# A change to a kernel

A Trainium2 kernel in raw Bass. Each change is traced through the code before it is run; then its result is given, and at the end why.

## The inputs

From the reference program:

~~~python
D_MODEL = 1024
BATCH = 1
SEQ = 256
DEPTH = 2
PLE_DIM = 256
HEAD_DIM = 128
MIX_WIDTH = D_MODEL
N_HEADS_A = MIX_WIDTH // (2 * HEAD_DIM)
A_QK_DIM = HEAD_DIM // 2
A_V_DIM = HEAD_DIM
N_HEADS_B = MIX_WIDTH // (2 * HEAD_DIM)
N_HEADS_C = MIX_WIDTH // HEAD_DIM
ROPE_THETA = 500000.0
ROPE_FRACTION = 4
QBLK = 128
DILATED_PATTERNS = ((128, 1), (512, 4), (2048, 16))
FORGET_BIAS_INIT = 2.0
RMS_EPS = 1e-6
N_EVEN = (DEPTH + 1) // 2
N_ODD = DEPTH // 2
A_QK_WIDTH = N_HEADS_A * 2 * A_QK_DIM
A_V_WIDTH = N_HEADS_A * A_V_DIM
B_WIDTH = N_HEADS_B * HEAD_DIM
EVEN_IN = 2 * A_QK_WIDTH + A_V_WIDTH + 3 * B_WIDTH + N_HEADS_B + MIX_WIDTH
ODD_IN = 4 * MIX_WIDTH
GRID_W = 64
CTX_LEN = 256
HEAD_DIM_2 = 64
A_HEADS = (D_MODEL // HEAD_DIM_2) // 2
A_KV_HEADS = 2
A_WIDTH = A_HEADS * HEAD_DIM_2
B_HEADS = (D_MODEL // HEAD_DIM_2) // 2
B_WIDTH_2 = B_HEADS * HEAD_DIM_2
DECAY_LORA = 64
ICLR_LORA = 64
GATE_LORA = 128
C_HEADS = D_MODEL // HEAD_DIM_2
C_KV_HEADS = 4
def setup_inputs(seed=0):
    out = dict(first_inputs(seed))
    for name, value in second_inputs(seed + 1).items():
        if name != "x":
            out[name + "_2"] = value
    return out
def setup_inputs(seed=0):
    import zlib
    import numpy as np
    out = dict(_drawn_inputs(seed))
    spreads = {}
    factors = {'norm_g': 4.308,
     'b_forget': 64.0,
     'qn_a': 8.0,
     'kn_a': 8.0,
     'qn_b': 8.0,
     'kn_b': 8.0,
     'lam_q1': 8.0,
     'lam_q2': 2.767,
     'subln_g': 8.0,
     'qn_c': 8.0,
     'kn_c': 8.0,
     'b_mod_2': 11.476,
     'q_gain_2': 64.0,
     'k_gain_2': 64.0,
     'rwkv_w2_2': 5.659,
     'rwkv_a0_2': 3.381,
     'rwkv_a2_2': 2.744,
     'rwkv_k_k_2': 64.0,
     'rwkv_k_a_2': 59.576,
     'rwkv_gn_w_2': 64.0,
     'rwkv_gn_b_2': 64.0,
     'sink_2': 177.449,
     'ctx_2': 5.187,
     'c_ctx_2': 5.608,
     'ffn_in_2': 4.73,
     'ffn_out_2': 4.756,
     'rwkv_r_k_2': 8.0,
     'odd_w_in_2': 8.0,
     'odd_w_out_2': 8.0}
    for name, (base, spread) in spreads.items():
        noise = np.random.default_rng([zlib.crc32(name.encode()), seed]).standard_normal(out[name].shape)
        drawn = base * np.exp(spread * noise) if base else spread * noise
        out[name] = __import__('jax').numpy.asarray(drawn.astype(out[name].dtype))
    for name, factor in factors.items():
        out[name] = (out[name] * factor).astype(out[name].dtype)
    return out
~~~

## The kernel

This version passes the check below. Parts that the changes do not touch are left out, as marked.

~~~python
from contextlib import ExitStack
import numpy as np
import concourse.bass as bass
from concourse import mybir
ALU = mybir.AluOpType
ACT = mybir.ActivationFunctionType
F32 = mybir.dt.float32
F32R = mybir.dt.float32r
I32 = mybir.dt.int32
AX_X = mybir.AxisListType.X
P = 128
D = 1024
KC = D // P
SEQ = 256
CTX = 256
TOK = SEQ + CTX
COLS = 256
TILE = KC * COLS
RING = 3
BANKS = 8
SPLITS = 2
D_FF = 2816
FFC = D_FF // P
C = 64
# ... lines 25 to 29 left out
MOD_TILES = 9 * D // COLS
LEVELS = 6
class Unit:
    def __init__(self, scores, parts, outs, dst, bufs, mask=None, sink=None, pad=None, minus=False):
        self.scores, self.parts, self.outs, self.dst, self.bufs = scores, parts, outs, dst, bufs
# ... lines 35 to 123 left out
def columns(widths):
    at, out = 0, {}
# ... lines 126 to 129 left out
def schedule(s):
# ... lines 131 to 170 left out
    s["finish_modulation"](0)
    s["barrier"]()
    s["norm"]("split", (0, 0), TOK, summed=False)
# ... lines 174 to 180 stand in the diff
    s["barrier"]()
    s["qk"]("q_g", 0, 4, TOK, "q_gain", 64, 0.125, "pair")
    s["qk"]("k_g", 0, 1, TOK, "k_gain", 64, 1.0, "pair")
# ... lines 184 to 187 left out
    s["features"]("w_in_r", 0, 8, TOK, "shift", chunks=15)
# ... lines 189 to 198 left out
    s["features"]("w_out_2e", 0, 4, TOK, "x_mod", src="o2", mod=(0, 5))
    s["barrier"]()
    s["norm"]("split", (0, 6), TOK)
    s["ffn"](0, 1, TOK)
    s["finish_modulation"](1)
    s["barrier"]()
    s["norm"]("split", (1, 0), TOK)
# ... lines 206 to 212 stand in the diff
    s["qk"]("q_w", 0, 8, TOK, None, 64, 0.125, "pair_w")
    s["qk"]("q_w", 8, 2, TOK, None, 64, 1.0, "pair_w")
    s["barrier"]()
    s["attend"]("window")
    s["barrier"]()
    s["features"]("w_out_2o", 0, 4, SEQ, "x_mod", src="o2", mod=(1, 5))
    s["barrier"]()
    s["norm"]("split", (1, 6), SEQ)
# ... lines 221 to 224 left out
class Modulation:
    def __init__(self):
        self.taken, self.limit = 0, MOD_TILES
    def take(self):
        if self.taken >= self.limit:
            return None
        self.taken += 1
        return self.taken - 1
# ... lines 233 to 237 left out
FF_OUT_PARTS = [(0, 8), (8, 8), (16, 6)]
def weight_order():
    order = []
    side = Modulation()
    def beside():
        if (t := side.take()) is not None:
            order.append(("w_mod", t // MOD_TILES, t % MOD_TILES))
# ... lines 245 to 248 left out
    def tokens(name, tile0, tiles, tok, dst, col, half=None):
# ... lines 250 to 271 left out
    names = ("start rope_tables norm forget barrier qk attend subln gate_z load_two load_window "
# ... lines 273 to 276 left out
class Half:
    def __init__(self, kind, tile, m, k0, nk, c):
        self.kind, self.tile, self.m, self.k0, self.nk, self.c = kind, tile, m, k0, nk, c
def ffn_halves(order, n):
    halves = []
    for at, (name, which, j) in enumerate(order):
        if name == "ffn_in" and which == n:
            kind, j = ("gate", j) if j < FF_IN_PAIRS else ("up", j - FF_IN_PAIRS)
            halves += [Half(kind, at, m, 0, KC, 2 * j + m) for m in range(2)]
        elif name == "ffn_out" and which == n:
# ... lines 287 to 292 stand in the diff
    def next(self):
        self.n += 1
        return (self.n - 1) % BANKS, (self.n - 1) // BANKS
class Tally:
    def __init__(self):
        self.seen = {}
    def __call__(self, name, more):
        before = self.seen.get(name, 0)
        self.seen[name] = before + more
        return before
def build(nc, ins, out):
    order = weight_order()
    with ExitStack() as ctx:
        def sb(name, shape, dt=F32, stack=ctx):
            return stack.enter_context(nc.sbuf_tensor(name, shape, dt))
        sems = {}
        def sem(name):
            if name not in sems:
                sems[name] = ctx.enter_context(nc.semaphore(name))
            return sems[name]
        psum = [ctx.enter_context(nc.psum_tensor(f"bank{b}", [P, 512], F32)) for b in range(BANKS)]
        bank_full = [sem(f"bank_full{b}") for b in range(BANKS)]
        bank_free = [sem(f"bank_free{b}") for b in range(BANKS)]
        slot_loaded = [sem(f"slot_loaded{r}") for r in range(RING)]
        x = sb("x", [P, KC, TOK])
        with ExitStack() as own:
            hn = sb("hn", [P, KC, TOK], F32, own)
        w_hi = sb("w_hi", [P, SPLITS, KC, P], F32R)
        w_lo = sb("w_lo", [P, SPLITS, KC, P], F32R)
# ... lines 322 to 325 left out
        par = sb("par", [P, par_n])
        modv = sb("modv", [P, 2, 9, KC, 2])
        c_silu = sb("c_silu", [P, 2, D])
        rstd = sb("rstd", [P, TOK])
        tmp = sb("tmp", [P, TOK])
        sq2 = sb("sq2", [P, 2, TOK])
        rs2 = sb("rs2", [P, 2, TOK])
        ms2 = sb("ms2", [P, 2, TOK])
# ... lines 334 to 339 stand in the diff
        def param(name, k=0, n=1):
            a, _ = par_at[name]
            return par[:, a + k:a + k + n]
        ident, ones, blk = const("ident"), const("ones"), const("blk")
        def phase(name, shapes, stack=None):
            if stack is not None:
                return {n: sb(f"{name}_{n}", s, dt, stack) for n, (s, dt) in shapes.items()}
# ... lines 347 to 352 stand in the diff
            "const": f(one_n), "small": f(s1_n), "pos_i": ([P, SEQ], I32), "pos": f(SEQ),
            "rope": f(4, SEQ), "turn": f(SEQ),
            "q": f(16, SEQ), "v": f(2, D), "z": f(KC, SEQ), "o": f(KC, SEQ), "cum": f(3, SEQ),
            "s": f(2, 512), "p": f(3, 512), "pT": f(2, 512)})
        two_at, two_n = columns({n: CONST_WIDTH[n] for n in CONST_GROUPS["two"]})
        s2_at, s2_n = columns(SMALL_TWO)
        with ExitStack() as stack:
# ... lines 360 to 373 stand in the diff
        mod_tiles = [n for n, (name, _, _) in enumerate(order) if name == "w_mod"]
        halves_of = [ffn_halves(order, n) for n in range(4)]
        def split_half(n):
            if n < SPLITS:
# ... lines 378 to 383 stand in the diff
        def pick(tensor, at, name):
            a, b = at[name]
# ... lines 386 to 396 left out
        DEST = {"q_a": ph1["q"][:, 0:8, :], "q_b": ph1["q"][:, 8:16, :], "q_c": ph1["q"], "z": ph1["z"], "v1": ph1["v"],
# ... lines 398 to 409 left out
        rec_chunks = [ph3["r"][:, m, :] for m in range(4)] + [ph3["k"][:, m, :] for m in range(4)] + \
# ... lines 411 to 488 left out
        def wkv_order():
# ... lines 490 to 503 left out
            for i in range(4):
                ahead = list(prepare(i + 1)) if i < 3 else []
                for k, this in enumerate(advance(i)):
# ... lines 507 to 509 left out
            return slice(h * C, (h + 1) * C)
        def by_parity(h):
            return by_head(4 * (h % 2) + h // 2)
# ... lines 513 to 520 stand in the diff
            return t.rearrange("p (n s w) -> p n s w", s=2, w=1 << lvl)[:, :, parity, :]
        block = ctx.enter_context(nc.Block())
        @block.sync
        def _(sp):
# ... lines 525 to 528 left out
            for n in range(len(order)):
                if n >= RING:
                    before = [name == "w_mod" for name, _, _ in order[:n - RING + 1]]
                    if before[-1]:
                        sp.wait_ge(sem("mod_tile_used"), sum(before))
                    else:
                        sp.wait_ge(sem("tile_used"), len(before) - sum(before))
                sp.dma_start(ring[n % RING][:], ins["stream"][n]).then_inc(slot_loaded[n % RING], 16)
        @block.tensor
        def _(pe):
            turns, tally, side = Turns(), Tally(), Modulation()
            tile_no = [0]
# ... lines 541 to 545 left out
                pe.wait_ge(sem("pe_step"), chain[0])
            def take_bank():
                b, use = turns.next()
# ... lines 549 to 560 stand in the diff
                if done_tiles[0]:
                    mm.then_inc(sem("tile_used"), done_tiles[0])
                    done_tiles[0] = 0
            def beside():
                if side.take() is not None:
                    tile_no[0] += 1
# ... lines 567 to 583 left out
            def norm(kind, which, tok, summed):
                if summed:
                    return
                n = tally("squares", KC)
                bank, full = take_bank()
                for kc in range(KC):
                    pe.wait_ge(sem("squares"), n + kc + 1)
                    mm = pe.matmul(bank[:, 0:tok], ones, hn[:, kc, 0:tok], start=kc == 0, stop=kc == KC - 1)
                mm.then_inc(full, 1)
            def wait_normed(kc):
                pe.wait_ge(sem("normed"), tally.seen.get("normed", 0) - KC + kc + 1)
# ... lines 595 to 603 stand in the diff
                        if 2 * j + m >= chunks:
                            continue
                        bank, full = take_bank()
                        for kc in range(KC):
                            if src == "hn":
# ... lines 609 to 614 left out
                    if name != "w_in_a" or tile0 != 2:
# ... lines 616 to 667 left out
            def attend(kind):
# ... lines 669 to 671 left out
                for i in range(n + 3):
                    if i < n:
                        u = us[i]
                        bank, full = take_bank()
                        at = 0
# ... lines 677 to 736 left out
            def ffn(layer, which, tok):
                halves = halves_of[2 * layer + which]
                b_h, b_w = tally("hidden", FFC), tally("w_split", len(halves))
                for n, h in enumerate(halves):
                    pe.wait_ge(sem("w_split"), b_w + n + 1)
# ... lines 742 to 753 left out
                    high, low = split_half(n)
                    for kc in range(h.nk):
                        k = h.k0 + kc
                        if h.kind == "out":
                            hi, lo, last = ph5["h_hi"][:, k, 0:tok], ph5["h_lo"][:, k, 0:tok], k == FFC - 1
                            if h.c == 0:
                                pe.wait_ge(sem("hidden"), b_h + k + 1)
                        else:
                            hi, lo, last = ph5["x_hi"][:, kc, 0:tok], ph5["x_lo"][:, kc, 0:tok], kc == KC - 1
# ... lines 763 to 769 left out
                            mm.then_inc(sem("w_used"), 1)
# ... lines 771 to 806 left out
            def wkv(d):
# ... lines 808 to 810 left out
                pairs, halves = wkv_pairs(d), wkv_halves(d)
# ... lines 812 to 818 left out
                for what, i, *more in wkv_order():
# ... lines 820 to 852 left out
                    else:
# ... lines 854 to 858 left out
                        vt = ph3["vt"]
# ... lines 860 to 920 left out
        def _(act):
            turns, tally = Turns(), Tally()
            stage_no = [0]
            chain = [0]
            def link(ins):
                chain[0] += 1
                ins.then_inc(sem("act_step"), 1)
                act.wait_ge(sem("act_step"), chain[0])
            def full_bank():
                b, use = turns.next()
                act.wait_ge(bank_full[b], use + 1)
                return psum[b], bank_free[b]
            def wait_read(free):
                act.wait_ge(free, (turns.n - 1) // BANKS + 1)
# ... lines 935 to 945 left out
            def rope_tables():
                other_table()
                act.wait_ge(sem("angles"), 4)
                for k in range(4):
                    last = nc.scalar.activation(ph1["rope"][:, k, :], ph1["rope"][:, k, :], ACT.Sin)
                last.then_inc(sem("rope_ready"), 1)
            def features(name, tile0, tiles, tok, dst, src="hn", chunks=None, mod=None):
# ... lines 953 to 958 stand in the diff
                        if c >= chunks:
                            continue
                        if dst == "x_mod":
                            if c == 4:
                                turns.next()
                            b, use = turns.next()
                            act.wait_ge(bank_free[b], use + 1)
# ... lines 966 to 968 left out
                        else:
                            bank, free = full_bank()
                            nc.scalar.activation(DEST[dst][:, c, 0:tok], bank[:, 0:tok],
                                                 ACT.Silu if dst == "z" else ACT.Copy).then_inc(free, 1)
            def tokens(name, tile0, tiles, tok, dst, col, half=None):
                for j in range(tiles):
                    width, c0 = (COLS, (col + j) * COLS) if half is None else (P, 0)
                    for t in range(tok // P):
                        bank, free = full_bank()
                        nc.scalar.activation(DEST[dst][:, t, c0:c0 + width], bank[:, 0:width], ACT.Copy).then_inc(free, 1)
            def forget():
# ... lines 980 to 983 left out
                act.nop().then_inc(free, 1)
# ... lines 985 to 1003 left out
            def square(c, tok):
                if c >= 4:
                    act.wait_ge(sem("square_taken"), taken[0] + c - 3)
                nc.scalar.activation(squares[c % 4][:, 0:tok], x[:, c, 0:tok], ACT.Square).then_inc(sem("squares"), 1)
# ... lines 1008 to 1019 stand in the diff
                    for kc in range(KC):
                        nc.scalar.activation(hn[:, kc, 0:tok], x[:, kc, 0:tok], ACT.Square).then_inc(sem("squares"), 1)
                    turns.next()
# ... lines 1023 to 1030 stand in the diff
                        act.wait_ge(sem("x_scaled"), b + kc + 1)
                        for k in range(tok // SEQ):
                            cols = slice(k * SEQ, (k + 1) * SEQ)
# ... lines 1034 to 1044 stand in the diff
                def square(i):
                    nc.scalar.activation(sq2[:, i % 2, :], steps[i], ACT.Square).then_inc(sem("qk_squares"), 1)
                if gain:
# ... lines 1048 to 1056 left out
            def attend(kind):
# ... lines 1058 to 1061 left out
                for i in range(n + 3):
                    if i < n:
                        u = us[i]
                        b, use = turns.next()
                        act.wait_ge(sem("max_ready"), b_max + i + 1)
                        w = u.width // u.parts
                        for k in range(u.parts):
                            src = (u.bufs["s"][:, i % 2, :] if u.mask is not None else psum[b])[:, k * w:(k + 1) * w]
                            last = nc.scalar.activation(u.bufs["p"][:, i % 3, k * w:(k + 1) * w], src, ACT.Exp,
                                                        bias=stats[:, i % 4, k:k + 1],
                                                        accum_out=stats[:, i % 4, 2 + k:3 + k])
                        if u.sink is not None:
                            nc.scalar.activation(stats[:, i % 4, 3:4], u.sink, ACT.Exp, bias=stats[:, i % 4, 0:1])
                            last = nc.scalar.activation(stats[:, i % 4, 6:7], u.pad, ACT.Exp, bias=stats[:, i % 4, 0:1])
                        if u.mask is None:
                            last.then_inc(bank_free[b], 1)
                            act.wait_ge(bank_free[b], use + 1)
                            act.nop().then_inc(sem("exp_ready"), 1)
                        else:
                            last.then_inc(sem("exp_ready"), 1)
                    if 2 <= i < n + 2:
                        u = us[i - 2]
                        bank, free = full_bank()
                        nc.scalar.activation(u.bufs["pT"][:, (i - 2) % 2, :], bank[:, :], ACT.Copy).then_inc(sem("pT_ready"), 1)
                        act.wait_ge(sem("pT_ready"), tally.seen.get("pT", 0) + i - 1)
                        act.nop().then_inc(free, 1)
                    if i >= 3:
# ... lines 1089 to 1092 left out
                        nc.scalar.activation(u.dst, bank[p0:p0 + dv, 0:k * P].rearrange("p (k t) -> p k t", k=k),
                                             ACT.Copy).then_inc(free, 1)
# ... lines 1095 to 1100 left out
            def embed(layer):
                b = tally("ple_done", KC)
                other_table()
                for c in range(KC):
                    bank, free = full_bank()
                    nc.scalar.activation(hn[:, c, 0:SEQ], bank[:, 0:SEQ], ACT.Copy).then_inc(free, 1)
                    wait_read(free)
                for c in range(KC):
# ... lines 1109 to 1113 left out
                    act.nop().then_inc(sem("ple_gate"), 1)
            def ffn(layer, which, tok):
                halves = halves_of[2 * layer + which]
                b_g, b_p, b_u = tally("gate_ready", FFC), tally("product_ready", FFC), tally("w_used", len(halves) - 1)
                other_table()
                act.wait_ge(sem("normed"), tally.seen["normed"])
                def updated(h):
                    b, use = pair_of[h.c // 2][h.m]
                    act.wait_ge(bank_free[b], use + 1)
                    square(h.c, tok)
                pair_of = {}
                for n, h in enumerate(halves):
# ... lines 1126 to 1142 left out
                    before = halves[n - 1]
# ... lines 1144 to 1153 left out
                    nc.scalar.activation(ph3["lora"][:, k, :], ph3["lora"][:, k, :], func).then_inc(sem("lora_in"), 1)
# ... lines 1155 to 1157 left out
                    nc.scalar.activation(sq2[:, m % 2, :], ph3["kk"][:, m, :], ACT.Square).then_inc(sem("kk_squares"), 1)
# ... lines 1159 to 1182 left out
            def wkv(d):
                b_t1, b_x, b_u, b_s = tally("inner_ready", 4 * 2 * (LEVELS - 1)), tally("chunk_x", 8), tally("chunk_u", 8), \
                    tally("state_ready", 9)
                halves = wkv_halves(d)
# ... lines 1187 to 1228 left out
                act.wait_ge(sem("normed"), tally.seen.get("normed", 0))
# ... lines 1230 to 1241 left out
        def _(dve):
            turns, tally, side = Turns(), Tally(), Modulation()
            stage_no, chain = [0], [0]
            V = nc.vector
            def link(ins):
                chain[0] += 1
                ins.then_inc(sem("dve_step"), 1)
                dve.wait_ge(sem("dve_step"), chain[0])
            def full_bank():
                b, use = turns.next()
                dve.wait_ge(bank_full[b], use + 1)
                return psum[b], bank_free[b]
            def wait_read(free):
                dve.wait_ge(free, (turns.n - 1) // BANKS + 1)
            def modulate(t, parts=range(4)):
                at, layer, j = mod_tiles[t], t // MOD_TILES, t % MOD_TILES
                for part in parts:
                    if part == 0:
                        dve.wait_ge(slot_loaded[at % RING], 16 * (at // RING + 1))
                        if t == 0:
                            dve.wait_ge(sem("c_silu_ready"), 1)
                    w = ring[at % RING][:, part // 2 * D:(part // 2 + 1) * D]
                    dst = modv[:, layer].rearrange("p v k c -> p (v k) c")[:, 2 * j + part // 2, part % 2:part % 2 + 1]
                    link(V.scalar_tensor_tensor(ms2[:].rearrange("p a b -> p (a b)"), w, 1.0, c_silu[:, part % 2, :],
                                                ALU.mult, ALU.mult, accum_out=dst))
                    if part == 3:
                        dve.nop().then_inc(sem("mod_tile_used"), 1)
            def beside():
                if (t := side.take()) is not None:
                    modulate(t)
# ... lines 1272 to 1285 left out
            def rope_tables():
                magic = 1.5 * 2 ** 23
                two_pi = 2 * np.pi
                hi = float(np.float32(6.28125))
                mid = float(np.float32(np.round((two_pi - hi) * 2 ** 20) / 2 ** 20))
                lo = float(two_pi - hi - mid)
                dve.wait_ge(sem("one_in"), 48)
                link(V.tensor_copy(ph1["pos"][:], ph1["pos_i"][:]))
                for k, name in enumerate(("freq_a", "freq_c")):
# ... lines 1295 to 1303 left out
                    V.tensor_scalar(cos, cos, -1.0, float(np.pi / 2), ALU.mult, ALU.add).then_inc(sem("angles"), 2)
                dve.wait_ge(sem("rope_ready"), 1)
            roots = [0]
            def mean(v, tok, scale, eps_value, taken=None):
                if taken is None:
                    bank, free = full_bank()
                else:
                    b, use = taken
                    dve.wait_ge(bank_full[b], use + 1)
                    bank, free = psum[b], bank_free[b]
                link(V.tensor_scalar(v, bank[:, 0:tok], scale, eps_value, ALU.mult, ALU.add))
                dve.nop().then_inc(free, 1)
                dve.nop().then_inc(sem("mean_ready"), 1)
            def refine(r, v):
                roots[0] += 1
                dve.wait_ge(sem("root_ready"), roots[0])
                link(V.tensor_tensor(v, v, r, ALU.mult))
                link(V.scalar_tensor_tensor(v, v, -0.5, r, ALU.mult, ALU.mult))
# ... lines 1322 to 1333 stand in the diff
                summed = kind != "gain" if summed is None else summed
                mean(ms2[:, 0, 0:tok], tok, 1.0 / D, EPS, sums[-1] if summed else None)
# ... lines 1336 to 1363 stand in the diff
                        if c >= chunks:
                            continue
                        if dst == "x":
                            bank, free = full_bank()
                            V.tensor_tensor(x[:, c, 0:tok], bank[:, 0:tok], x[:, c, 0:tok], ALU.add).then_inc(free, 1)
                        elif dst == "x_mod":
                            if c == 4:
# ... lines 1371 to 1387 stand in the diff
                        beside()
            def gated_add(bank, free, layer, v, c, tok):
                parts = [(0, slice(0, SEQ)), (1, slice(SEQ, TOK))][:tok // SEQ]
                for k, cols in parts:
                    last = V.scalar_tensor_tensor(x[:, c, cols], bank[:, cols], modv[:, layer, v, c, k:k + 1],
                                                  x[:, c, cols], ALU.mult, ALU.add)
                last.then_inc(free, 1)
            def tokens(name, tile0, tiles, tok, dst, col, half=None):
# ... lines 1396 to 1412 left out
            def qk(dst, c0, n, tok, gain, dim, scale, rope):
                steps = steps_of(dst, c0, n, tok)
                n = len(steps)
                def chunks(t):
                    return t.rearrange("p (c t) -> p c t", t=tok)
                for i in range(n + 2):
# ... lines 1419 to 1428 left out
                    if i >= 2 and rope:
# ... lines 1430 to 1433 left out
                        V.tensor_tensor(chunks(qq), chunks(qq), cos, ALU.mult).then_inc(free, 1)
                        wait_read(free)
                        link(V.tensor_tensor(qq, qq, tmp[:, :], ALU.add))
            def attend(kind):
# ... lines 1438 to 1440 left out
                for i in range(n + 3):
                    if i < n:
# ... lines 1443 to 1450 left out
                        if u.mask is not None:
                            dve.nop().then_inc(free, 1)
# ... lines 1453 to 1456 left out
                    if 1 <= i < n + 1:
# ... lines 1458 to 1466 left out
                        for k in range(u.parts):
                            pk = u.bufs["p"][:, (i - 1) % 3, k * w:(k + 1) * w]
                            last = V.tensor_scalar(pk, pk, st[:, 4 + k:5 + k], None, ALU.mult)
                        last.then_inc(sem("p_ready"), 1)
# ... lines 1471 to 1483 left out
            def embed(layer):
# ... lines 1485 to 1487 left out
                for c in range(KC):
                    turns.next()
                    dve.wait_ge(sem("ple_gate"), b + c + 1)
                    V.tensor_tensor(hn[:, c, 0:SEQ], hn[:, c, 0:SEQ], sq2[:, c % 2, 0:SEQ], ALU.mult).then_inc(sem("ple_done"), 1)
# ... lines 1492 to 1505 left out
            def ffn(layer, which, tok):
                halves = halves_of[2 * layer + which]
                b_g, b_p, b_h = tally("gate_ready", FFC), tally("product_ready", FFC), tally("hidden_hi", FFC)
                def hidden_low(c):
                    dve.wait_ge(sem("hidden_hi"), b_h + c + 1)
                    V.tensor_tensor(ph5["h_lo"][:, c, 0:tok], ffn_hidden[:, c % 2, 0:tok],
                                    ph5["h_hi"][:, c, 0:tok].bitcast(F32), ALU.subtract).then_inc(sem("hidden"), 1)
                for n, h in enumerate(halves):
                    if SPLITS <= n + 1 < len(halves):
                        split_low(halves, n + 1)
                    before = halves[n - 1] if n else h
# ... lines 1517 to 1524 left out
                    elif h.kind == "up":
# ... lines 1526 to 1530 left out
                        dve.nop().then_inc(free, 1)
                    else:
                        if h.k0 == 0 and h.m == 0:
                            if h.c == 4:
                                sums.append(turns.next())
                            pair = [turns.next(), turns.next()]
                        if h.k0 + h.nk == FFC:
                            b, use = pair[h.m]
                            dve.wait_ge(bank_full[b], use + 1)
# ... lines 1540 to 1545 stand in the diff
                for m in range(4):
                    V.tensor_scalar(ph3["kk"][:, m, :], ph3["k"][:, m, :], param("k_k", m), None, ALU.mult).then_inc(sem("kk_scaled"), 1)
                for m in range(4):
                    mean(ms2[:, m % 2, :], TOK, 1.0, EPS)
                    refine(rs2[:, m % 2, :], ms2[:, m % 2, :])
                    link(V.tensor_tensor(ph3["kk"][:, m, :], ph3["kk"][:, m, :], rs2[:, m % 2, :], ALU.mult))
                    turns.next()
                for t in range(4):
                    turns.next()
            def decays(d):
                def chunks(t):
# ... lines 1557 to 1561 left out
                for m in range(4):
# ... lines 1563 to 1568 left out
                        link(V.tensor_copy(ph3["total"][:, m, :], chunks(inc)[:, :, C - 1]))
                        link(V.tensor_tensor(chunks(exc), ph3["total"][:, m, :].unsqueeze(2).broadcast_to([P, 8, C]),
                                             chunks(inc), ALU.subtract))
                        link(V.tensor_tensor(inc, exc, lw, ALU.add))
                    dve.nop().then_inc(sem("logs"), 1)
# ... lines 1574 to 1576 left out
                    link(V.tensor_copy(ph3["total"][:, m, :], chunks(inc)[:, :, edge]))
                    link(V.tensor_tensor(inc, inc, ph3["r"][:, m, :], ALU.mult))
                    link(V.tensor_tensor(exc, exc, ph3["kk"][:, m, :], ALU.mult))
# ... lines 1580 to 1582 left out
                    link(V.tensor_tensor(a, a, ph3["kk"][:, m, :], ALU.mult))
                    link(V.tensor_tensor(bt, bt, a, ALU.mult))
            def wkv(d):
                st = ph3["state"]
                link(V.memset(st[:, 0], 0.0))
                dve.nop().then_inc(sem("state_ready"), 1)
# ... lines 1589 to 1591 left out
                for what, i, *more in wkv_order():
# ... lines 1593 to 1595 left out
                    elif what == "products":
# ... lines 1597 to 1599 left out
                        if k == 0:
# ... lines 1601 to 1603 left out
                            dve.nop().then_inc(free, 1)
# ... lines 1605 to 1608 left out
                            dve.nop().then_inc(sem("level_ready"), 1)
                        else:
# ... lines 1611 to 1614 left out
                            dve.nop().then_inc(free, 1)
                            if k == 2 and half == 1:
                                dve.nop().then_inc(sem("scores_ready"), 1)
                    elif what == "outer":
# ... lines 1619 to 1626 left out
                        dve.nop().then_inc(free, 1)
                        if lvl < LEVELS - 1:
                            mask_b(half, lvl + 1)
                        dve.nop().then_inc(sem("level_ready"), 1)
                    elif what == "state":
# ... lines 1632 to 1635 left out
                        b3 = bank[:, 0:4 * C].rearrange("p (g c) -> p g c", g=4)
# ... lines 1637 to 1641 left out
                    elif what == "y":
                        n = wkv_pairs(d)[i] * 2 + wkv_halves(d)[more[0]]
                        bank, free = full_bank()
                        b3 = bank[:, 0:4 * C].rearrange("p (g c) -> p g c", g=4)
# ... lines 1646 to 1664 left out
                    V.tensor_tensor(ph3["kk"][:, m, :], bank[:, :], ph3["v"][:, m, :], ALU.mult).then_inc(free, 1)
# ... lines 1666 to 1673 left out
                        link(V.tensor_tensor(y, y, ph3["kk"][:, m - 1, :], ALU.add))
# ... lines 1675 to 1692 left out
def _by_head(order, width=64):
# ... lines 1694 to 1708 left out
    order = weight_order()
# ... lines 1710 to 1771 left out
~~~

## The check

Each version is built for the chip and then run in the instruction-level simulator with its race detector on. The run must end, and the outputs must be finite and agree with the reference within bounds. A version can fail by a data race, a semaphore race, a deadlock, NaN or inf, wrong values, a read of memory that it has not written, or a refusal by the build. The simulator fills memory that was never written with NaN and refuses most reads of bytes that still belong to an earlier tile.

## Change 1, to the kernel above

~~~diff
--- before.py
+++ after.py
@@ -174,7 +174,7 @@
     s["ffn"](0, 0, TOK)
     s["barrier"]()
     s["load_two"]()
-    s["norm"]("mod", (0, 3), TOK)
+    s["norm"]("mixed", (0, 3), TOK)
     s["features"]("w_in_a", 0, 2, TOK, "q_g")
     s["features"]("w_in_a", 2, 1, TOK, "k_g", chunks=1)
     s["tokens"]("w_in_a", 2, 1, TOK, "v_g", 0, half=1)
@@ -206,7 +206,7 @@
     s["ffn"](1, 0, TOK)
     s["barrier"]()
     s["load_window"]()
-    s["norm"]("mod", (1, 3), TOK)
+    s["norm"]("mixed", (1, 3), TOK)
     s["features"]("w_in_w", 0, 5, TOK, "q_w")
     s["tokens"]("w_in_w", 5, 1, TOK, "v_w", 0)
     s["barrier"]()
@@ -287,6 +287,12 @@
             part, j = j
             halves += [Half("out", at, m, *FF_OUT_PARTS[part], 2 * j + m) for m in range(2)]
     return halves
+def feature_halves(order, name, tile0, tiles, chunks):
+    halves = []
+    for j in range(tiles):
+        at = order.index((name, 0, tile0 + j))
+        halves += [Half("feature", at, m, 0, KC, 2 * j + m) for m in range(2) if 2 * j + m < chunks]
+    return halves
 class Turns:
     def __init__(self):
         self.n = 0
@@ -334,6 +340,7 @@
         stats = sb("stats", [P, 4, 8])
         gains = sb("gains", [P, 8])
         lam = sb("lam", [P, 8])
+        keep = sb("keep", [P, 15])
         def const(name):
             a, b = base_at[name]
             return base[:, a:b]
@@ -347,6 +354,7 @@
             with ExitStack() as own:
                 return phase(name, shapes, own)
         f = lambda *s: ([P, *s], F32)
+        parts_of_x, parts_of_w = ([P, KC, TOK], F32R), ([P, SPLITS, KC, P], F32R)
         one_at, one_n = columns({n: CONST_WIDTH[n] for n in CONST_GROUPS["one"]})
         s1_at, s1_n = columns(SMALL_ONE)
         ph1 = phase("one", {
@@ -360,14 +368,17 @@
             common = phase("mix", {"const": f(two_n), "small": f(s2_n), "o": f(KC, TOK)}, stack)
             ph2 = phase("two", {"q": f(4, TOK), "k": f(1, TOK), "v": f(4, P),
                                 "s": f(2, 512), "p": f(3, 512), "pT": f(2, 512)})
-            ph3 = phase("rec", {"r": f(4, TOK), "k": f(4, TOK), "v": f(4, TOK), "kk": f(4, TOK), "g": f(4, TOK),
+            ph3 = phase("rec", {"r": f(4, TOK), "k": f(4, TOK), "v": f(4, TOK), "lora": f(3, TOK), "kk": f(4, TOK), "g": f(4, TOK),
                                 "lw": f(4, TOK), "bt": f(4, TOK), "kt": f(4, TOK), "rt": f(4, TOK),
-                                "vt": f(4, 512), "lora": f(3, TOK), "total": f(4, 8)})
+                                "vt": f(4, 512), "total": f(4, 8)})
+            mixed = [phase("mix_in", {"before": f(15, TOK), "x_hi": parts_of_x, "x_lo": parts_of_x, "w_hi": parts_of_w, "w_lo": parts_of_w})]
             for ph in (ph2, ph3):
                 ph.update(common)
         win_at, win_n = columns({n: CONST_WIDTH[n] for n in CONST_GROUPS["win"]})
         ph4 = phase("win", {"const": f(win_n), "q": f(10, TOK), "v": f(4, 256), "o": f(KC, TOK),
-                            "s": f(2, 512), "p": f(3, 512), "pT": f(2, 512)})
+                            "s": f(2, 512), "p": f(3, 512), "pT": f(2, 512),
+                            "x_hi": parts_of_x, "x_lo": parts_of_x, "w_hi": parts_of_w, "w_lo": parts_of_w})
+        mixed.append(ph4)
         ph5 = phase("ffn", {n: ([P, k, TOK], F32R) for n, k in (("x_hi", KC), ("x_lo", KC), ("h_hi", FFC), ("h_lo", FFC))})
         ffn_gate, ffn_hidden = sq2, rs2
         squares = [sq2[:, 0, :], sq2[:, 1, :], rs2[:, 0, :], rs2[:, 1, :]]
@@ -378,6 +389,9 @@
                 chunks = slice(FFC - 2 * (SPLITS - n), FFC - 2 * (SPLITS - n) + 2)
                 return [ph5[name][:, chunks, :].rearrange("p c (k m) -> p (c k) m", m=P) for name in ("h_hi", "h_lo")]
             return w_hi[:, n % SPLITS], w_lo[:, n % SPLITS]
+        def mixed_half(layer):
+            return lambda n: (mixed[layer]["w_hi"][:, n % SPLITS], mixed[layer]["w_lo"][:, n % SPLITS])
+        BY_PARTS = {("w_in_a", 0): 0, ("w_in_r", 0): 0, ("w_in_w", 0): 1}
         def raw_half(h):
             return ring[h.tile % RING][:].rearrange("p (k c) -> p k c", k=KC)[:, 0:h.nk, h.m * P:(h.m + 1) * P]
         rate_a, y_sum = hn[:, 0:4, :], hn[:, 4:8, :]
@@ -513,8 +527,6 @@
         def by_pair(h):
             return by_head(h // 2)
         eye8 = c2("eye64").unsqueeze(1).broadcast_to([P, 8, C])
-        def heads(t):
-            return t.rearrange("p (h c) -> p h c", h=8)
         def four(t):
             return t.rearrange("p (h c) -> p h c", h=4)
         def blocks(t, lvl, parity):
@@ -549,12 +561,17 @@
                 if use:
                     pe.wait_ge(bank_free[b], use)
                 return psum[b], bank_full[b]
+            done_tiles = [0]
             def take_tile():
                 n = tile_no[0]
                 tile_no[0] += 1
+                if done_tiles[0]:
+                    b, use = (turns.n - 1) % BANKS, (turns.n - 1) // BANKS
+                    pe.wait_ge(bank_full[b], use + 1)
+                    pe.nop().then_inc(sem("tile_used"), done_tiles[0])
+                    done_tiles[0] = 0
                 pe.wait_ge(slot_loaded[n % RING], 16 * (n // RING + 1))
                 return ring[n % RING]
-            done_tiles = [0]
             def release_tile():
                 done_tiles[0] += 1
             def first(mm):
@@ -595,9 +612,35 @@
             def norm_and_count(kind, which, tok, summed=None):
                 norm(kind, which, tok, kind != "gain" if summed is None else summed)
                 tally("normed", KC)
+            def by_parts(halves, layer):
+                b_w = tally("w_split", len(halves))
+                for n, h in enumerate(halves):
+                    ends_tile = h is halves[-1] or halves[n + 1].tile != h.tile
+                    pe.wait_ge(sem("w_split"), b_w + n + 1)
+                    tile_no[0] = h.tile + 1
+                    if ends_tile:
+                        release_tile()
+                    bank, full = take_bank()
+                    high, low = mixed_half(layer)(n)
+                    for kc in range(KC):
+                        wait_normed(kc)
+                        hi, lo = mixed[layer]["x_hi"][:, kc, :], mixed[layer]["x_lo"][:, kc, :]
+                        mm = pe.matmul(bank[:, :], high[:, kc, :], hi, start=kc == 0, stop=False)
+                        if kc == 0:
+                            first(mm)
+                        mm = pe.matmul(bank[:, :], high[:, kc, :], lo, start=False, stop=False)
+                        if kc == 0 and n > 0:
+                            mm.then_inc(sem("w_used"), 1)
+                        mm = pe.matmul(bank[:, :], low[:, kc, :], hi, start=False, stop=kc == KC - 1)
+                    mm.then_inc(full, 1)
+                    if ends_tile:
+                        beside()
             def features(name, tile0, tiles, tok, dst, src="hn", chunks=None, mod=None):
                 a = SRC["o2w"] if name == "w_out_2o" else SRC[src]
                 chunks = 2 * tiles if chunks is None else chunks
+                if (name, tile0) in BY_PARTS:
+                    by_parts(feature_halves(order, name, tile0, tiles, chunks), BY_PARTS[name, tile0])
+                    return
                 for j in range(tiles):
                     w = take_tile()
                     for m in range(2):
@@ -953,6 +996,21 @@
                 chunks = 2 * tiles if chunks is None else chunks
                 if dst == "z":
                     other_table()
+                if (name, tile0) in BY_PARTS:
+                    layer = BY_PARTS[name, tile0]
+                    halves = feature_halves(order, name, tile0, tiles, chunks)
+                    used = tally("w_used", len(halves) - 1)
+                    if name == "w_in_r":
+                        split_high(halves, 0, used, mixed_half(layer), 0)
+                    for n, h in enumerate(halves):
+                        if n + 1 < len(halves):
+                            split_high(halves, n + 1, used, mixed_half(layer), 0)
+                        if dst == "shift":
+                            turns.next()
+                        else:
+                            bank, free = full_bank()
+                            nc.scalar.activation(DEST[dst][:, h.c, :], bank[:, :], ACT.Copy).then_inc(free, 1)
+                    return
                 for j in range(tiles):
                     for m in range(2):
                         c = 2 * j + m
@@ -1008,12 +1066,12 @@
                 if c == KC - 1:
                     taken[0] += 4
             taken = [0]
-            def split_high(halves, n, used):
+            def split_high(halves, n, used, place=split_half, private=SPLITS):
                 h = halves[n]
                 act.wait_ge(slot_loaded[h.tile % RING], 16 * (h.tile // RING + 1))
-                if n >= 2 * SPLITS:
+                if n >= SPLITS + private:
                     act.wait_ge(sem("w_used"), used + n - SPLITS + 1)
-                nc.scalar.activation(split_half(n)[0][:, 0:h.nk, :], raw_half(h), ACT.Copy).then_inc(sem("w_hi_ready"), 1)
+                nc.scalar.activation(place(n)[0][:, 0:h.nk, :], raw_half(h), ACT.Copy).then_inc(sem("w_hi_ready"), 1)
             def norm_stage(kind, which, tok, summed):
                 exp_and_ln()
                 if not summed:
@@ -1023,8 +1081,11 @@
                 if kind == "split":
                     for n in range(SPLITS):
                         split_high(halves_of[2 * which[0] + (which[1] > 0)], n, 0)
+                if kind == "mixed":
+                    name, tiles = (("w_in_a", 2), ("w_in_w", 5))[which[0]]
+                    split_high(feature_halves(order, name, 0, tiles, 2 * tiles), 0, 0, mixed_half(which[0]), 0)
                 root(rstd[:, 0:tok], ms2[:, 0, 0:tok])
-                if kind in ("mod", "split"):
+                if kind in ("split", "mixed"):
                     layer, v = which
                     b = tally("x_scaled", KC)
                     for kc in range(KC):
@@ -1034,11 +1095,9 @@
                             last = nc.scalar.activation(hn[:, kc, cols], hn[:, kc, cols], ACT.Identity,
                                                         scale=modv[:, layer, v + 1, kc, k:k + 1],
                                                         bias=modv[:, layer, v, kc, k:k + 1])
-                        if kind == "mod":
-                            last.then_inc(sem("normed"), 1)
-                        else:
-                            link(last)
-                            nc.scalar.activation(ph5["x_hi"][:, kc, 0:tok], hn[:, kc, 0:tok], ACT.Copy).then_inc(sem("x_hi_ready"), 1)
+                        link(last)
+                        x_hi = (ph5 if kind == "split" else mixed[layer])["x_hi"]
+                        nc.scalar.activation(x_hi[:, kc, 0:tok], hn[:, kc, 0:tok], ACT.Copy).then_inc(sem("x_hi_ready"), 1)
             def qk(dst, c0, n, tok, gain, dim, scale, rope):
                 steps = steps_of(dst, c0, n, tok)
                 exp_and_ln()
@@ -1322,12 +1381,12 @@
                 link(V.scalar_tensor_tensor(r, v, 1.5, r, ALU.add, ALU.mult))
             sums = []
             split_base = [0]
-            def split_low(halves, n):
+            def split_low(halves, n, place=split_half):
                 h = halves[n]
                 if n == 0:
                     split_base[0] = tally("w_hi_ready", len(halves))
                 dve.wait_ge(sem("w_hi_ready"), split_base[0] + n + 1)
-                high, low = split_half(n)
+                high, low = place(n)
                 V.tensor_tensor(low[:, 0:h.nk, :], raw_half(h), high[:, 0:h.nk, :].bitcast(F32),
                                 ALU.subtract).then_inc(sem("w_split"), 1)
             def norm(kind, which, tok, summed=None):
@@ -1336,28 +1395,59 @@
                 if kind == "split":
                     halves = halves_of[2 * which[0] + (which[1] > 0)]
                     split_low(halves, 0)
+                if kind == "mixed":
+                    name, tiles = (("w_in_a", 2), ("w_in_w", 5))[which[0]]
+                    split_low(feature_halves(order, name, 0, tiles, 2 * tiles), 0, mixed_half(which[0]))
                 refine(rstd[:, 0:tok], ms2[:, 0, 0:tok])
-                b_hi = tally("x_hi_ready", KC) if kind == "split" else 0
+                b_hi = tally("x_hi_ready", KC) if kind in ("split", "mixed") else 0
                 def low_part(kc):
                     dve.wait_ge(sem("x_hi_ready"), b_hi + kc + 1)
-                    V.tensor_tensor(ph5["x_lo"][:, kc, 0:tok], hn[:, kc, 0:tok], ph5["x_hi"][:, kc, 0:tok].bitcast(F32),
+                    to = ph5 if kind == "split" else mixed[which[0]]
+                    V.tensor_tensor(to["x_lo"][:, kc, 0:tok], hn[:, kc, 0:tok], to["x_hi"][:, kc, 0:tok].bitcast(F32),
                                     ALU.subtract).then_inc(sem("normed"), 1)
                 for kc in range(KC):
-                    if kind in ("mod", "split"):
+                    if kind in ("split", "mixed"):
                         V.tensor_tensor(hn[:, kc, 0:tok], x[:, kc, 0:tok], rstd[:, 0:tok], ALU.mult).then_inc(sem("x_scaled"), 1)
                         if kind == "split" and kc == 1:
                             split_low(halves, 1)
-                        if kind == "split" and kc >= 2:
+                        if kc >= 2:
                             low_part(kc - 2)
                     else:
                         g = param("norm_g", 8 * which + kc) if kind == "gain" else param("final", kc)
                         V.scalar_tensor_tensor(hn[:, kc, 0:tok], x[:, kc, 0:tok], g, rstd[:, 0:tok],
                                                ALU.mult, ALU.mult).then_inc(sem("normed"), 1)
-                if kind == "split":
+                if kind in ("split", "mixed"):
                     low_part(KC - 2)
                     low_part(KC - 1)
+            def shift(c):
+                bank, free = full_bank()
+                b3 = bank[:, :].rearrange("p (s t) -> p s t", s=2)
+                d3 = rec_chunks[c].rearrange("p (s t) -> p s t", s=2)
+                link(V.tensor_scalar(d3, b3, keep[:, c:c + 1], None, ALU.mult))
+                link(V.scalar_tensor_tensor(d3[:, :, 1:SEQ], b3[:, :, 0:SEQ - 1], param("mu", c),
+                                            d3[:, :, 1:SEQ], ALU.mult, ALU.add))
+                V.scalar_tensor_tensor(d3[:, :, 0:SEQ - 1], b3[:, :, 1:SEQ], param("mu", 15 + c),
+                                       d3[:, :, 0:SEQ - 1], ALU.mult, ALU.add).then_inc(free, 1)
             def features(name, tile0, tiles, tok, dst, src="hn", chunks=None, mod=None):
                 chunks = 2 * tiles if chunks is None else chunks
+                if (name, tile0) in BY_PARTS:
+                    place = mixed_half(BY_PARTS[name, tile0])
+                    halves = feature_halves(order, name, tile0, tiles, chunks)
+                    if name == "w_in_r":
+                        split_low(halves, 0, place)
+                    for n, h in enumerate(halves):
+                        if n + 1 < len(halves):
+                            split_low(halves, n + 1, place)
+                        if dst == "shift":
+                            shift(h.c)
+                        else:
+                            turns.next()
+                        if h.m == 0:
+                            t = side.take()
+                        if t is not None:
+                            alone = h.m == 0 and n + 1 == len(halves)
+                            modulate(t, range(4) if alone else [2 * h.m, 2 * h.m + 1])
+                    return
                 for j in range(tiles):
                     for m in range(2):
                         c = 2 * j + m
@@ -1371,17 +1461,6 @@
                                 sums.append(turns.next())
                             bank, free = full_bank()
                             gated_add(bank, free, mod[0], mod[1], c, tok)
-                        elif dst == "shift":
-                            bank, free = full_bank()
-                            b3 = bank[:, :].rearrange("p (s t) -> p s t", s=2)
-                            d3 = rec_chunks[c].rearrange("p (s t) -> p s t", s=2)
-                            link(V.tensor_tensor(gains[:, 6:7], param("mu", c), param("mu", 15 + c), ALU.add))
-                            link(V.tensor_scalar(gains[:, 6:7], gains[:, 6:7], -1.0, 1.0, ALU.mult, ALU.add))
-                            link(V.tensor_scalar(d3, b3, gains[:, 6:7], None, ALU.mult))
-                            link(V.scalar_tensor_tensor(d3[:, :, 1:SEQ], b3[:, :, 0:SEQ - 1], param("mu", c),
-                                                        d3[:, :, 1:SEQ], ALU.mult, ALU.add))
-                            V.scalar_tensor_tensor(d3[:, :, 0:SEQ - 1], b3[:, :, 1:SEQ], param("mu", 15 + c),
-                                                   d3[:, :, 0:SEQ - 1], ALU.mult, ALU.add).then_inc(free, 1)
                         else:
                             turns.next()
                     if name != "w_in_a" or tile0 != 2:
@@ -1540,6 +1619,8 @@
                             gated_add(psum[b], bank_free[b], layer, 2 if which == 0 else 8, h.c, tok)
             def load_two():
                 dve.wait_ge(sem("two_in"), 32)
+                link(V.tensor_tensor(keep[:], param("mu", 0, 15), param("mu", 15, 15), ALU.add))
+                link(V.tensor_scalar(keep[:], keep[:], -1.0, 1.0, ALU.mult, ALU.add))
             def load_window():
                 dve.wait_ge(sem("window_in"), 16)
             def rwkv_features():
~~~

### Trace

**1. The hunks.**
- Schedule: both `"mod"` norms become `"mixed"`.
- `feature_halves`: builds `Half` items from `order.index((name, 0, tile0 + j))`.
- `keep`: a new [P, 15] SBUF tensor, 60 bytes per partition.
- Phases: `lora` moves behind `v` in `ph3`. A new overlay `mix_in` appears. `ph4` gains x and w parts.
- `mixed_half` and `BY_PARTS` are added, `heads` is removed.
- PE: `take_tile` may wait `bank_full` and increment `tile_used` by a nop. `by_parts` is new.
- ACT: a split loop in `features`, `place` and `private` in `split_high`, and x_hi for mixed.
- DVE: the same for low parts, plus `shift`, and `keep` computed in `load_two`.

**2. Does `mix_in` overlay anything live?** `before` is 15·512·4 = 30 KiB. `ph2` takes q 8, k 2, v 2, s 4, p 6, pT 4 = 26 KiB, so the qk and attend work on `ph2` stays below x_hi. In `ph3`, r, k, v and lora take 8+8+8+6 = 30 KiB, exactly `before`. `rec_chunks` begins with r and k; the rest is unprinted, but 15 chunks match these four. So the writes of `shift` miss x_hi. x_hi covers 30..46, x_lo 46..62, w_hi 62..70, w_lo 70..78 KiB. `kk`, `g`, `lw`, `bt`, `kt` and `rt` lie there.

**3. Can `kk` be written while PE still reads x_hi?** DVE writes `kk` after `shift(14)`, whose `full_bank` waits for the last matmul of half 14. TensorE matmuls complete in program order (the Trainium skill, TensorE: Matmul & The Clock Gate), so every x_hi read is over. The barriers of lines 189 to 198 are not printed, but this wait suffices for DVE.

**4. Space.** `mix_in` totals 78 KiB, while `ph3` is 86 KiB plus 128 bytes in the same place. `ph4` grows from 54 to 102 KiB plus its constants, and `ph5` already takes 60·2 = 120 KiB. The window constants may reach 18 KiB before the peak moves. `win_n` is unprinted, so the total cannot be formed. `keep` adds 60 bytes.

**5. Does `hn` survive?** `hn` is freed at once, so the global `w_hi` and `w_lo` occupy its bytes. The mixed path passes `mixed_half(...)`, never those. The later `tokens` reads of `hn` stay valid.

**6. Slots of the w parts.** `private=0` makes ACT wait from n = 2: `used + n - 1`.
- n = 2 waits for one increment, made by half 1's second matmul. Half 0 (slot 0) is then complete.
- n = 9 waits for 8, from half 8. Half 7, the last reader of slot 1, is complete.
- n = 14 waits for 13, from half 13. Half 12 is complete.

PE increments for n > 0, giving len−1, which equals ACT's tally. DVE writes `low` after `w_hi_ready`, so it inherits the order. n = 0 and 1 of `w_in_r` reuse slots of `w_in_a`, with a barrier between.

**7. Counts.** `w_in_a`: the norm makes a list of 4, features 2 tiles → 4. `w_in_w`: 10 and 10. `w_in_r`: 15, with `split_low(halves, 0, place)` opening its own base. ACT increments `w_hi_ready` 4, 15 and 10 times, matching DVE's tally at n = 0. PE's `w_split` tally uses the same lengths.

**8. Norm handshakes.** ACT issues split 0 before `root`, and DVE's `split_low` precedes `refine`, which waits on root. ACT needs only the tile for the split, so there is no cycle. Per kc, DVE raises `x_scaled`, and ACT scales, links, writes x_hi and raises `x_hi_ready`. DVE at kc ≥ 2 makes `low_part(kc-2)`, then 6 and 7 after the loop: 8 `normed`. PE's `wait_normed(kc)` thus covers hi, lo and `hn`. All `normed` increments now come from DVE.

**9. Ring trips in `w_in_r`.** Take R0 M0 R1 M1 R2.
- DVE n = 0: split 1 of R0, `shift(0)`, M0 parts 0,1.
- n = 1: split 2 needs R1, whose slot held an older entry. M0 parts 2,3 raise `mod_tile_used`.
- M1 needs R0's slot, released by half 1's first matmul after `w_split` covers both halves, so ACT's and DVE's raw reads are done.
- n = 3: split 4 needs R2, in M0's slot, free since n = 1.
- n = 14: m = 0 and last, so `alone` gives `range(4)`, and part 3 still increments.

An earlier pending release leaves through half 0's `first(mm)`. PE half n needs only split n, while split n+1 needs PE half n. The chain advances.

**10. Ring without modulation tiles.** In `w_in_w`, W3 needs W0's slot, released at half 1; DVE asks for W3 at n = 5. `t` is assigned at m = 0 before use and is None.

**11. `take_tile`'s new wait.** Could it wait for a bank not yet filled? It takes the last turn. In `features` the last chunk's bank has had its matmul with `then_inc(full, 1)` issued. For `x_mod` the sum bank is taken before chunk 4's bank, as ACT's `turns.next()` order shows, so it is never last. In ffn a pair stays open across parts, which would hang if ffn called `take_tile` with a release pending; lines 742 to 753 are unprinted, though ffn waits on `w_split` for its weights.

**12. Is the nop increment sound?** The PSUM page of the Trainium skill warns that a nop's increment does not mean prior matmuls completed. Here `pe.wait_ge(bank_full[b], use + 1)` stands first, fired by the last matmul itself. The tile's reads are complete, as are earlier `tile_used` increments.

**13. Tile numbering.** `tile_no[0] = h.tile + 1`, then `beside()` adds one at each tile end. DVE takes once per tile at m = 0. Counts agree: 2, 8 and 5. The tuple's middle 0 lies in unprinted lines 245 to 248.

**14. Bank turns.** PE takes one bank per half. For q dsts ACT uses `full_bank` and DVE `turns.next()`; for shift the roles swap. Each side advances once per half.

**15. `keep`.** It is 1 − (mu + mu'), both steps linked, before any `shift`. The old code computed the same per chunk. `par` is read from `load_two` on; its load is unprinted, but norm gains come from the same tensor earlier. Operands are [P, 15] in SBUF.

**16. Legality and names.** hi and lo are F32R on both sides of the matmul, each output is one 512-column bank, and the first matmul of each group starts it. The three products drop only lo·lo. `heads` has no printed user; a hidden one would stop the build. No printed line uses norm kind `"mod"` any more.

**17. Weighing.** No fault was found. The riskiest new access is PE's read of x_hi against `ph3` writes to `kk`, closed by `full_bank` in `shift(14)`. The residual risks are `ph4`'s size and the hidden lines of ffn. The forecast is a pass.

Verdict before the run: it passes the check (chance of passing: 84 in 100).

### Result

The version deadlocked.

~~~text
DeadlockException: Deadlock detected!
simulate(): machine quiescent with 13 timeline(s) still parked — deadlock:
  Core 0: PE waits for an instruction of its own.
  Core 0: PE is stuck at I-9824 (EventSemaphore, just before kernel.py:653): bank_full4 (Sem104) is 87 and must be >= 88. PE I-9876 (Matmult, kernel.py:595) would add 1, but comes 41 instructions after this wait, on the same engine; 36 more instructions would add to it.
  Core 0: PL is stuck at I-25619 (EventSemaphore): barrier_Pool_Activation_PE_DVE_SP_gather (Sem96) is 0 and must be >= 4. ACT I-25610 (Drain, just after kernel.py:1289) would add 1, but comes 996 instructions after I-18237, where ACT is stuck; 3 more instr
~~~

## Trying a fix

PE parks on `bank_full4` at 87 of 88. The named increment is PE's own Matmult, 41 instructions later; the last line of the message is cut. The changed `take_tile` waits for the bank of the last turn whenever a release is pending. In `features` to `"x_mod"`, ACT takes the sum bank by `turns.next()` before chunk 4's turn, while PE's printed `take_bank()` serves the chunk alone. PE therefore likely takes the sum bank after chunk 3, before tile 2's `take_tile`. Its final matmul needs the squares of later chunks, so step 11's claim that it is never last fails. The repair must not wait for that open bank. Skipping the early release only at `j == 2` leaves it to `first(mm)`, as before the change, and keeps it elsewhere. Both `"x_mod"` calls share this line.

~~~diff
--- before.py
+++ after.py
@@ -563,8 +563,8 @@
                 return psum[b], bank_full[b]
             done_tiles = [0]
-            def take_tile():
+            def take_tile(closed=True):
                 n = tile_no[0]
                 tile_no[0] += 1
-                if done_tiles[0]:
+                if closed and done_tiles[0]:
                     b, use = (turns.n - 1) % BANKS, (turns.n - 1) // BANKS
                     pe.wait_ge(bank_full[b], use + 1)
@@ -643,5 +643,5 @@
                     return
                 for j in range(tiles):
-                    w = take_tile()
+                    w = take_tile(dst != "x_mod" or j != 2)
                     for m in range(2):
                         if 2 * j + m >= chunks:
~~~

At tile 2 the pending count stays in `done_tiles` and leaves on chunk 4's first matmul, so totals of `tile_used` do not change. Tile 2 is loaded without it, since its ring slot held an entry three places back. At tiles 0, 1 and 3 the last turn belongs to a bank whose final matmul is already issued. The risks are a hidden caller that leaves a bank open, and layer 1's mixed path, which this deadlock may have hidden. A pass is likely. Chance of passing: 83 in 100.

The patched version passed the check.

The run confirms that the open bank at tile 2 was the fault, and that no later one was hidden; the patched version was not run on a chip. The patch cures it and keeps the early release at the other tiles, giving it up only at tile 2. That the count leaves on chunk 4's first matmul, and that tile 0 finds its bank filled, rested on left-out lines. The printed code shows no other place to mend.

## Why change 1 failed

The rule that decides, from the code and the first run's message: an engine cannot wait for an increment that it issues later itself. Before the change `take_tile` had no wait on a bank, and a pending release left through `first(mm)`, which waits for nothing. A chip would hang too (not run): the Trainium skill's page on debugging hangs lists unsatisfiable waits, and its TensorE page keeps matmuls in program order.

The trace in hindsight. Step 11 went wrong. It asked the right question, then closed it with "the sum bank is taken before chunk 4's bank, as ACT's `turns.next()` order shows, so it is never last". It assumed that no `take_tile` falls between those two turns. Chunk 4 is m = 0 of j = 2, so a new tile begins exactly there. PE's printed loop goes from `w = take_tile()` through the `chunks` test to `bank, full = take_bank()` with no turn for the sum, which places the sum's turn before the tile; the line that takes it is left out. Walking j = 1, then j = 2 would have shown it.

Step 12 leaned on the same error: "fired by the last matmul itself" holds only if the latest turn's bank belongs to a matmul already issued. Its point about the nop is sound where the wait can be met, and the patched version passed with the nop in place. Step 11's concern about ffn was left to unprinted lines. The patched version leaves ffn as it was and ran to the end, so no such hang exists there. Step 17 carried the error on: its "No fault was found" rests on step 11, and its residual risks leave out the sum bank.

To carry over. When a change makes PE wait on the bank of its latest turn, list every bank taken early and filled late, such as a running sum, and walk the turn order across each call of the helper, including the tile boundary where the extra bank is taken.
